# A change to a kernel

A Trainium2 kernel in raw Bass for eight cores. Each change is traced through the code before it is run; then its result is given, and at the end why.

## The inputs

From the reference program:

~~~python
D_MODEL = 1024
BATCH = 16
SEQ = 2048
DEPTH = 2
CHUNK = 64
N_MIXERS = 2
N_A = (DEPTH + 1) // 2
N_B = DEPTH // 2
CONV_W = 3
CONV_GROUPS = 16
HG_EXPAND = 128
HG_HEADS = D_MODEL // HG_EXPAND
HG_DV = D_MODEL // HG_HEADS
MEM_LEN = 256
X_HEADS = 4
X_HEAD_DIM = D_MODEL // X_HEADS
D_FF = ((8 * D_MODEL // 3 + 255) // 256) * 256
EPS = 1e-6
kernel_name = "hybrid_shortconv_hgrn2_memxattn"
def setup_inputs(seed: int = 0) -> dict:
    key = jax.random.key(seed)
    ks = jax.random.split(key, 24)
    d = D_MODEL
    def w(k, shape, fan_in):
        return jax.random.normal(k, shape, jnp.float32) * fan_in ** -0.5
    def gain(k, shape):
        return 1.0 + 0.02 * jax.random.normal(k, shape, jnp.float32)
    return {
        "x": jax.random.normal(ks[0], (BATCH, SEQ, d), jnp.float32),
        "mem": jax.random.normal(ks[1], (BATCH, MEM_LEN, d), jnp.float32),
        "norm_mix": gain(ks[2], (DEPTH, d)),
        "conv_w_in": w(ks[3], (N_A, d, 3 * d), d),
        "conv_w": w(ks[4], (N_A, CONV_W, d), CONV_W),
        "conv_w_out": w(ks[5], (N_A, d, d), d),
        "hgrn_w_in": w(ks[6], (N_B, d, 4 * d), d),
        "hgrn_w_out": w(ks[7], (N_B, d, d), d),
        "hgrn_norm": gain(ks[8], (N_B, d)),
        "hgrn_lb": 0.5 * jax.random.normal(ks[9], (DEPTH, d), jnp.float32),
        "norm_xattn": gain(ks[10], (DEPTH, d)),
        "norm_mem": gain(ks[11], (DEPTH, d)),
        "xattn_w_q": w(ks[12], (DEPTH, d, d), d),
        "xattn_w_kv": w(ks[13], (DEPTH, d, 2 * d), d),
        "xattn_w_o": w(ks[14], (DEPTH, d, d), d),
        "norm_ffn": gain(ks[15], (DEPTH, d)),
        "ffn_w_in": w(ks[16], (DEPTH, d, 2 * D_FF), d),
        "ffn_w_out": w(ks[17], (DEPTH, D_FF, d), D_FF),
        "final_norm": gain(ks[18], (d,)),
    }
~~~

## The kernel

This version passes the check below. Parts that the changes do not touch are left out, as marked.

~~~python
import numpy as np
from contextlib import ExitStack
import concourse.bass as bass
import concourse.mybir as mybir
from concourse.bass_utils import run_bass_kernel_spmd
F32 = mybir.dt.float32
BF16 = mybir.dt.bfloat16
U16 = mybir.dt.uint16
ALU = mybir.AluOpType
AF = mybir.ActivationFunctionType
AX = mybir.AxisListType
D = 1024
DFF = 2816
MEM = 256
EPS = 1e-6
NSLOT = 4
FFN_GROUPS = ((0, 8), (8, 8), (16, 6))
NU = 16
class Ledger:
    def __init__(self, nc, es, table):
        self.nc = nc
        self.es = es
        self.table = table
        self.count = {}
        self.at = {}
        self.bank = {}
        self.ends = {}
        self.sems = {}
    def sem(self, name):
        if name not in self.sems:
            self.sems[name] = self.es.enter_context(self.nc.semaphore("s_" + name))
        return self.sems[name]
    def inc(self, name, key, by=1):
        self.count[name] = self.count.get(name, 0) + by
        self.at[(name, key)] = self.count[name]
        return self.sem(name), by
    def value(self, name, key):
        return 1 if self.table is None else self.table.at[(name, key)]
    def bank_of(self, key):
        return 0 if self.table is None else self.table.bank[key]
    def end_of(self, k):
        return ("none", 0) if self.table is None else self.table.ends[k]
class Engine:
    def __init__(self, e, led):
        self.e = e
        self.led = led
        self.seen = {}
    def wait_ge(self, name, key):
        v = self.led.value(name, key)
        if v > self.seen.get(name, 0):
            self.seen[name] = v
            self.e.wait_ge(self.led.sem(name), v)
def ffn_pairs(gi):
    f0, nf = FFN_GROUPS[gi]
    return [f0 // 2 + q for q in range(nf // 2)]
# ... lines 56 to 78 left out
WEIGHTS = {n: i for i, n in enumerate(weight_blocks())}
def pack_weights(inputs):
    wp = np.zeros((len(WEIGHTS), 128, 8, 512), np.float32)
    for name, blocks in weight_blocks().items():
        j = WEIGHTS[name]
        for (wn, li, turned, r0, nkc, c0, ncol, dc) in blocks:
            w = inputs[wn][li].T if turned else inputs[wn][li]
            wp[j, :, :nkc, dc:dc + ncol] = w[r0:r0 + nkc * 128, c0:c0 + ncol].reshape(nkc, 128, ncol).transpose(1, 0, 2)
    return wp.reshape(len(WEIGHTS), 128, 8 * 512)
CST_NAMES = ["g_mix0", "g_xa0", "g_mem0", "g_ffn0", "g_mix1", "g_xa1", "g_mem1", "g_ffn1",
             "g_fin", "gn", "cw0", "cw1", "cw2", "lb0", "lb1"]
CST_OFF = {n: 8 * i for i, n in enumerate(CST_NAMES)}
NCST = 8 * len(CST_NAMES)
def _fm(v):
    return np.asarray(v, np.float32).reshape(8, 128).T
def pack_consts(inputs):
    parts = {"g_fin": inputs["final_norm"], "gn": inputs["hgrn_norm"][0],
             "lb0": inputs["hgrn_lb"][0], "lb1": inputs["hgrn_lb"][1]}
    for l in range(2):
        parts["g_mix%d" % l] = inputs["norm_mix"][l]
        parts["g_xa%d" % l] = inputs["norm_xattn"][l]
        parts["g_mem%d" % l] = inputs["norm_mem"][l]
        parts["g_ffn%d" % l] = inputs["norm_ffn"][l]
    for jj in range(3):
        parts["cw%d" % jj] = inputs["conv_w"][0][jj]
    return np.ascontiguousarray(np.concatenate([_fm(parts[n]) for n in CST_NAMES], axis=1))
def const_tables():
    s = np.arange(128)
    tri = (s[:, None] <= s[None, :]).astype(np.float32)
    return np.ascontiguousarray(np.concatenate([np.eye(128, dtype=np.float32), tri], axis=1))
def make_steps(NSEQ, NT):
    steps = []
    def add(kind, s, l, info, *uses):
        steps.append((kind, s, l, info, [(s, u) for u in uses]))
    def conv(s, m, tt):
        add("conv", s, 0, (m, tt), ("cin", m))
    def squares(s, l, name, tt, c0=0, c1=8):
        add("nsq", s, l, (name, tt, c0, c1))
    def sums(s, l, name, tt):
        add("nsum", s, l, (name, tt))
    def kv(l, k, d):
        add("kv", 0, l, (k, d), ("w" + k, l, d // 4))
    def hat(l, k, cb):
        add("hat", 0, l, (k, cb), ("wqT" if k == "k" else "wo", l, cb // 4))
    def out(s, l, name, p, nkc, tt):
        w = {"conv": ("cout", p), "xa": ("vhat", s, l, p)}.get(name) or ("fo", l, int(name[3:]), p)
        add("out", s, l, (name, p, nkc, tt), w)
    def closing_out(s, l, name, nkc, hook, first=None, ahead=False):
        for tt in range(NT):
            out(s, l, name, 0, nkc, tt)
            if tt == 0 and first is not None:
                add(first, s, l, None)
            if tt:
                sums(s, l, hook, tt - 1)
            early = ahead and tt in (1, 2)
            if early:
                squares(s + 1, 0, "mix0", tt - 1)
            else:
                squares(s, l, hook, tt, 0, 4)
            out(s, l, name, 1, nkc, tt)
            if early:
                sums(s + 1, 0, "mix0", tt - 1)
            squares(s, l, hook, tt, 0 if early else 4, 8)
    for s in range(NSEQ):
        if s == 0:
            squares(s, 0, "mix0", 0)
            sums(s, 0, "mix0", 0)
            conv(s, 0, 0)
            conv(s, 1, 0)
            squares(s, 0, "mix0", 1)
            sums(s, 0, "mix0", 1)
            conv(s, 0, 1)
            squares(s, 0, "mix0", 2)
            conv(s, 1, 1)
            sums(s, 0, "mix0", 2)
            conv(s, 2, 0)
            conv(s, 0, 2)
            conv(s, 1, 2)
# ... lines 157 to 232 left out
def emit(table, S, NSEQ):
    NT = S // 512
# ... lines 235 to 247 left out
    def piece_no(i, x=0):
        return place[steps[i][4][x]]
    nc = bass.Bass("TRN2", target_bir_lowering=False)
    xd = nc.dram_tensor("xT", [NSEQ, D, S], F32, kind="ExternalInput").ap()
    md = nc.dram_tensor("memT", [NSEQ, D, MEM], F32, kind="ExternalInput").ap()
    wpd = nc.dram_tensor("wp", [len(WEIGHTS), 128, 8 * 512], F32, kind="ExternalInput").ap()
    cstd = nc.dram_tensor("cst", [128, NCST], F32, kind="ExternalInput").ap()
    ctabd = nc.dram_tensor("ctab", [128, 256], F32, kind="ExternalInput").ap()
    od = nc.dram_tensor("outT", [NSEQ, D, S], F32, kind="ExternalOutput").ap()
    memd = nc.dram_tensor("memn1", [128, 8 * 512], BF16, kind="Internal").ap()
    hatd = nc.dram_tensor("hat", [2, 2, NSEQ, 2, 128, 8, 512], BF16, kind="Internal").ap()
    es = ExitStack()
    sb = lambda name, shape, dt: es.enter_context(nc.sbuf_tensor(name, shape, dt))
# ... lines 261 to 264 left out
    W = sb("work", [128, 46 * 256 + 16], F32)
    cst = sb("cst_sb", [128, NCST], F32)
    identb = sb("identb", [128, 128], BF16)
    onesb = sb("onesb", [128, 128], BF16)
# ... lines 269 to 276 left out
    PS = es.enter_context(nc.psum_tensor("ps", [128, 8 * 512], F32))
    led = Ledger(nc, es, table)
    inc = led.inc
    bank_of = led.bank_of
    def bank(b, n=1):
        return PS[:, b * 512:(b + n) * 512]
    def wf(k0, n):
        return W[:, int(k0 * 256):int(k0 * 256) + n]
    def wb(k0, n):
        return W[:, int(k0 * 256):int(k0 * 256) + n // 2].bitcast(BF16)
    def cc(name, c):
        o = CST_OFF[name] + c
        return cst[:, o:o + 1]
    def tsl(tt):
        return slice(tt * 512, (tt + 1) * 512)
    def nrm_early(key):
        return key[1] == "xa1" and key[2] < NT - 1
    def nrm_f_at(key):
        return (8 if nrm_early(key) else 36.0625) + 2 * (key[2] % 2)
    def nrm_q_at(key, c):
        if nrm_early(key):
            return 12 + c % 4
        return 40.0625 + c if c < 6 else (22 if key[1] in ("ffn0", "ffn1") else 34.0625) + c - 6
    def nrm_f(key):
        return wf(nrm_f_at(key), 512)
    def nrm_q(key, c):
        return wb(nrm_q_at(key, c), 512)
    MEMN_AT = (24, 0)
    STAGES = (2, 4)
    def memn(l, c, m0=0, n=512):
        if l == 1 and c >= 8:
            return aT[:, 6 + (c - 8) // 4, ((c - 8) % 4) * 512:((c - 8) % 4) * 512 + 512]
        return wb(MEMN_AT[l], 4096)[:, c * 512 + m0:c * 512 + m0 + n]
    def memraw(c):
        return wf(8, 4096)[:, c * 512:(c + 1) * 512]
    def kvT(d, m0, n):
        return wb(8, 4096)[:, d * 512 + m0:d * 512 + m0 + n]
    def stage(l, n):
        return wb(16 + 4 * (n % STAGES[l]), 2048)
    def hat_to(l, kv, n, h):
        if kv == "k":
            return stage(l, n).rearrange("p (s h m) -> p s h m", s=2, h=4)[:, :, h, :]
        return stage(l, n)[:, h * 512:(h + 1) * 512]
    def hat_from(l, kv, cb, h):
        ps = bank(bank_of(("hat", l, kv, cb, h)))
        return ps.rearrange("p (s m) -> p s m", s=2) if kv == "k" else ps
    def hat_no(kv, cb):
        return cb if kv == "k" else 8 + cb
    def xstage(tt, c):
        return wf(16 * tt, 4096)[:, c * 512:(c + 1) * 512]
    vcar = [wf(4, 514), wf(32, 514)]
    silu_buf = [wf(32, 512), wf(34, 512)]
    expP = [wb(24 + i, 512) for i in range(8)]
    hT_T = wf(0, 1024)
    h_qs = wf(4, 1024)
    h_L = wf(8, 1024)
    h_E = wf(12, 1024)
    h_v = [wb(16, 1024), wb(18, 1024)]
    h_q2 = [wb(20, 1024), wb(22, 1024)]
    h_k2 = wb(24, 1024)
    h_kT = wb(26, 1024)
    h_Am = wb(28, 1024)
    h_U = wf(30, 1024)
    h_Sd = wb(34, 1024)
    h_o2 = wb(36, 1024)
    h_y = wf(38, 1024)
    h_ri = wf(42, 1024)
    def blk(ap, i):
        return ap[:, i * 128:(i + 1) * 128]
    def half(ap, h):
        return ap[:, h * 512:(h + 1) * 512]
    def norm_src(key, c):
        s, name, tt = key
        if name == "mem":
            return memraw(c)
        if name == "mix0" and s > 0 and tt < 2:
            return xstage(tt, c)
        return xT[:, c, tsl(tt)]
    gname = {"mix0": "g_mix0", "mix1": "g_mix1", "xa0": "g_xa0", "xa1": "g_xa1", "ffn0": "g_ffn0",
             "ffn1": "g_ffn1", "fin": "g_fin"}
    def tensor_program(e):
        pe = Engine(e, led)
        ring = {"banks": list(range(8)), "n": 0, "freed": {}}
        def take(key, freed, b=None):
            if b is None:
                b = ring["banks"][ring["n"] % len(ring["banks"])]
                ring["n"] += 1
            if b in ring["freed"]:
                pe.wait_ge(*ring["freed"][b])
            ring["freed"][b] = freed
            led.bank[key] = b
            return bank(b)
        def piece(k):
            pe.wait_ge("slot%d" % (k % NSLOT), k)
            return slots[k % NSLOT]
        def norm_sums(key, b=None):
            ps = take(("nrm", key), ("nrm_ln", key), b)
            for c in range(8):
                pe.wait_ge("nrm_sq", (key, c))
                e.matmul(ps, lhsT=onesb[:], rhs=nrm_q(key, c), start=(c == 0),
                         stop=(c == 7)).then_inc(*inc("nrm_mm", (key, c)))
        def h_ready(s, ph, tt, kc):
            pe.wait_ge("nrm_h", ((s, ph, tt), kc))
        def conv(i, s, m, tt):
            slot = piece(piece_no(i))
            for sec in (2, 1, 0):
                freed = [("cv_a", (s, m, tt)), ("cv_v", (s, m, tt)), ("cv_u", (s, m, tt))][sec]
                ps = take(("conv", s, m, tt, sec), freed)
                for kc in range(8):
                    h_ready(s, "mix0", tt, kc)
                    mm = e.matmul(ps, lhsT=slot[:, kc, sec * 128:(sec + 1) * 128], rhs=hT[:, kc, tsl(tt)],
                                  start=(kc == 0), stop=(kc == 7))
                mm.then_inc(*inc("pe_conv", (s, m, tt, sec)))
            return "pe_conv", (s, m, tt, 0)
        def keys_values(i, l, kv, d):
            slot = piece(piece_no(i))
            j = d % 4
            if l == 0:
                pe.wait_ge("nrm_h", ((0, "mem", 0, 0), 7))
            else:
                pe.wait_ge("mld", 0)
            ps = take(("pkv", l, kv, d), ("pkv%d" % (d % 2), (l, kv, d)))
            for kc in range(8):
                mm = e.matmul(ps, lhsT=slot[:, kc, j * 128:(j + 1) * 128], rhs=memn(l, kc), start=(kc == 0), stop=(kc == 7))
            mm.then_inc(*inc("pe_pkv", (l, kv, d)))
            return "pe_pkv", (l, kv, d)
        def fold(i, l, kv, cb):
            slot = piece(piece_no(i))
            c = cb % 4
            for h in range(4):
                ps = take(("hat", l, kv, cb, h), ("hat%d" % (h % 2), (l, kv, cb, h)))
                for dk in range(2):
                    pe.wait_ge("pkv%d" % dk, (l, kv, 2 * h + dk))
                    if kv == "k":
                        mm = e.matmul(ps, lhsT=slot[:, 2 * h + dk, c * 128:(c + 1) * 128], rhs=kvT(2 * h + dk, 0, 512),
                                      start=(dk == 0), stop=(dk == 1))
                    else:
                        mm = e.matmul(ps, lhsT=kvT(2 * h + dk, c * 128, 128), rhs=slot[:, 2 * h + dk, :],
                                      start=(dk == 0), stop=(dk == 1))
                mm.then_inc(*inc("pe_hat", (l, kv, cb, h)))
            return "pe_hat", (l, kv, cb, 3)
        def out_tile(slot, s, l, name, p, nkc, tt):
            for mo in range(4):
                key = (s, l, name, p, tt, mo)
                ps = take(("out",) + key, ("o_x", key))
                for kc in range(nkc):
                    mm = e.matmul(ps, lhsT=slot[:, kc, mo * 128:(mo + 1) * 128], rhs=aT[:, kc, tsl(tt)],
                                  start=(kc == 0), stop=(kc == nkc - 1))
                mm.then_inc(*inc("pe_out", key))
        def out(i, s, l, info):
            name, p, nkc, tt = info
            slot = piece(piece_no(i))
            if name == "conv":
                pe.wait_ge("cv_a", (s, 7, tt))
            elif name == "xa":
                pe.wait_ge("sx_t", (s, l, 16 + 4 * tt + 3))
            else:
                pe.wait_ge("ff_a", (s, l, int(name[3:]), nkc - 1, tt))
            out_tile(slot, s, l, name, p, nkc, tt)
            return "pe_out", (s, l, name, p, tt, 3)
        def ffn_in(i, s, l, info):
            gi, lc0, tt = info
            slot = piece(piece_no(i))
            for l2 in range(2):
                key = (s, l, gi, lc0 + l2, tt)
                for ab in range(2):
                    ps = take(("ffn", key, ab), ("ff_s" if ab == 0 else "ff_a", key))
                    co = ab * 256 + l2 * 128
                    for kc in range(8):
                        h_ready(s, "ffn%d" % l, tt, kc)
                        mm = e.matmul(ps, lhsT=slot[:, kc, co:co + 128], rhs=hT[:, kc, tsl(tt)],
                                      start=(kc == 0), stop=(kc == 7))
                    mm.then_inc(*inc("pe_ffn", (key, ab)))
            return "pe_ffn", (key, 1)
        def turn(s, l, i):
            key = (s, l, i)
            ps = take(("tp", key), ("sx_t", key)).bitcast(BF16)
            pe.wait_ge("sx_n", key)
            for q in range(4):
                mm = e.transpose(blk(ps, q), blk(expP[i % 8], q), identb[:])
            mm.then_inc(*inc("pe_tp", key))
        def scores(st, s, l):
            for i in range(32):
# ... lines 460 to 463 left out
                for kc in range(8):
                    h_ready(s, "xa%d" % l, (i % 16) // 4, kc)
                    mm = e.matmul(ps, lhsT=hT[:, kc, i0:i0 + 128], rhs=slot[:, kc, :], start=(kc == 0), stop=(kc == 7))
                mm.then_inc(*inc("pe_sc", key))
                if i == 1:
                    norm_sums((s, "xa%d" % l, NT - 1))
# ... lines 470 to 473 left out
        def turns(s, l):
            for i in range(27, 32):
                turn(s, l, i)
        def hgrn(k0, s):
            def project(j, sec, h):
# ... lines 479 to 494 left out
                if h == 1:
                    mm.then_inc(*inc(name, (s, j)))
                    if tt == 3 and sec in (1, 3):
                        led.ends[k0 + 2 * g + sec // 2] = (name, (s, j))
            def turn_k(n):
                ps = take(("kT", s, n), ("d_kT", (s, n)), 4).bitcast(BF16)
                pe.wait_ge("d_k", (s, n))
                for b in range(4):
                    for h in range(2):
                        mm = e.transpose(blk(ps, 2 * b + h), blk(h_k2, 4 * h + b), identb[:])
                mm.then_inc(*inc("h_kT", (s, n)))
            def attend(n, h):
                ps = take(("A", s, n, h), ("d_m", (s, n, h)), 5 + h)
                pe.wait_ge("d_q", (s, n))
                for b in range(4):
                    c0 = (4 * h + b) * 128
                    mm = e.matmul(ps[:, b * 128 + 64:b * 128 + 128], lhsT=h_k2[:, c0:c0 + 128],
                                  rhs=h_q2[n % 2][:, c0 + 64:c0 + 128], start=(b == 0), stop=(b == 3))
                    if b == 0:
                        for x in range(4):
                            c1 = (4 * h + x) * 128
                            e.matmul(ps[0:64, x * 128:x * 128 + 64], lhsT=h_k2[:, c1:c1 + 64],
                                     rhs=h_q2[n % 2][:, c1:c1 + 64], start=False, stop=False)
                mm.then_inc(*inc("h_A", (s, n, h)))
            def outer(n, h):
                ps = take(("P", s, n, h), ("d_U", (s, n, h, 3)), 7 - h)
                pe.wait_ge("d_kT", (s, n))
                pe.wait_ge("a_v", (s, n))
                for b in range(4):
                    mm = e.matmul(blk(ps, b), lhsT=blk(h_kT, 2 * b + h), rhs=blk(h_v[n % 2], 2 * b + h),
                                  start=(b == 0), stop=(b == 3))
                mm.then_inc(*inc("h_P", (s, n, h)))
            def square_sums(n):
                pe.wait_ge("a_sq", (s, n))
                for h in range(2):
                    ps = take(("ss", s, n, h), ("a_rl", (s, n)), 4 + h)
                    mm = e.matmul(ps, lhsT=onesb[:], rhs=half(h_o2, h), start=True, stop=True)
                mm.then_inc(*inc("h_ss", (s, n)))
            def close(n):
                tt = n % 4
                for h in range(2):
                    ps = take(("O", s, n, h), ("d_y", (s, n)), 6 + h)
                    pe.wait_ge("d_m", (s, n, h))
                    for b in range(4):
                        mm = e.matmul(blk(ps, b), lhsT=blk(h_v[n % 2], 2 * b + h), rhs=blk(h_Am, 4 * h + b),
                                      start=(b == 0), stop=False)
                    for b in range(4):
                        if tt == 0 and b == 0:
                            continue
                        pe.wait_ge("p_Sd", (s, n, h, b))
                        mm = e.matmul(blk(ps, b), lhsT=blk(h_Sd, 4 * h + b), rhs=blk(h_q2[n % 2], 4 * h + b),
                                      start=False, stop=(b == 3))
                mm.then_inc(*inc("h_O", (s, n)))
            for j in range(NU):
                project(j, 0, 0)
# ... lines 550 to 572 left out
            n = NU - 1
            pe.wait_ge("d_f", (s, 12))
            out_tile(sl[0], s, 1, "hgrn", 0, 8, 0)
            turn_k(n)
# ... lines 577 to 581 left out
            square_sums(n - 1)
            pe.wait_ge("d_f", (s, 13))
            out_tile(sl[0], s, 1, "hgrn", 0, 8, 1)
            close(n)
            out_tile(sl[1], s, 1, "hgrn", 1, 8, 1)
            norm_sums((s, "xa1", 0))
            square_sums(n)
            pe.wait_ge("d_f", (s, 14))
            out_tile(sl[0], s, 1, "hgrn", 0, 8, 2)
            out_tile(sl[1], s, 1, "hgrn", 1, 8, 2)
            norm_sums((s, "xa1", 1))
            pe.wait_ge("d_f", (s, 15))
            out_tile(sl[0], s, 1, "hgrn", 0, 8, 3)
            led.ends[k0 + 8] = ("pe_out", (s, 1, "hgrn", 0, 3, 3))
# ... lines 596 to 598 left out
            ring["banks"] = list(range(8))
        pe.wait_ge("setup", 0)
        for i, (kind, s, l, info, _) in enumerate(steps):
            end = None
# ... lines 603 to 623 left out
    def scalar_program(e):
        act = Engine(e, led)
        chain = {}
        def norm_ready(key, c):
            s, name, tt = key
            if name == "mix0":
                if s > 0 and tt < 2:
                    act.wait_ge("xs%d" % tt, s)
                else:
                    act.wait_ge("xi%d_%d" % (tt, c // 2), s)
            elif name == "mem":
                act.wait_ge("mem", 0)
            else:
                stage_of = {"xa0": (0, "conv"), "xa1": (1, "hgrn"), "ffn0": (0, "xa"), "ffn1": (1, "xa"),
                            "mix1": (0, "ffn2"), "fin": (1, "ffn2")}[name]
                act.wait_ge("o_x", (s,) + stage_of + (c // 4, tt, c % 4))
        def norm_squares(key, cs):
            if key[1] == "xa1" and key[2] == NT - 1:
                act.wait_ge("d_f", (key[0], NU - 1))
            for c in cs:
                norm_ready(key, c)
                at = nrm_q_at(key, c)
                if at in chain:
                    act.wait_ge(*chain[at])
                chain[at] = ("nrm_mm", (key, c))
                e.activation(out=nrm_q(key, c), in_=norm_src(key, c), func=AF.Square).then_inc(*inc("nrm_sq", (key, c)))
        def norm_root(key):
            act.wait_ge("nrm_mm", (key, 7))
            at = nrm_f_at(key)
            if at in chain:
                act.wait_ge(*chain[at])
            chain[at] = ("nrm_h", ((0, "mem", 0, 1) if key[1] == "mem" else key, 7))
            r = nrm_f(key)
            e.activation(out=r, in_=bank(bank_of(("nrm", key))), func=AF.Ln, bias=EPS, scale=1.0 / D).then_inc(*inc("nrm_ln", key))
            act.wait_ge("nrm_ln", key)
            e.activation(out=r, in_=r, func=AF.Exp, scale=-0.5).then_inc(*inc("nrm_r", key))
        state = {"conv": [], "ffn": []}
        def conv(s, m, tt):
            k = (s, m, tt)
            done = state["conv"]
            two = done[-2] if len(done) > 1 else None
# ... lines 665 to 668 left out
            if two is not None:
                act.wait_ge("cv_a", two)
            e.activation(out=uz, in_=bank(bank_of(("conv",) + k + (2,))), func=AF.Copy).then_inc(*inc("cv_u", k))
            if tt > 0:
                act.wait_ge("cv_c", (s, m, tt - 1))
                e.activation(out=vb[:, 0:2], in_=car[:, 2 * m:2 * m + 2], func=AF.Copy).then_inc(*inc("cv_h", k))
            act.wait_ge("cv_v", k)
            e.activation(out=uz, in_=vb[:, 2:514], func=AF.Copy, scale=cc("cw2", m)).then_inc(*inc("cv_z2", k))
            if tt + 1 < NT:
                if tt > 0:
                    act.wait_ge("cv_h", k)
                e.activation(out=car[:, 2 * m:2 * m + 2], in_=vb[:, 512:514], func=AF.Copy).then_inc(*inc("cv_c", k))
        def keys_values(l, kv, d):
            if d % 2 == 0:
                act.wait_ge("pe_pkv", (l, kv, d))
                e.activation(out=kvT(d, 0, 512), in_=bank(bank_of(("pkv", l, kv, d))), func=AF.Copy).then_inc(*inc("pkv0", (l, kv, d)))
        def fold(l, kv, cb):
            n = hat_no(kv, cb)
            if n >= STAGES[l]:
                act.wait_ge("st%d" % (n % STAGES[l]), (l, n - STAGES[l]))
            for h in (0, 2):
                act.wait_ge("pe_hat", (l, kv, cb, h))
                e.activation(out=hat_to(l, kv, n, h), in_=hat_from(l, kv, cb, h), func=AF.Copy,
                             scale=1.0 / 16.0 if kv == "k" else 1.0).then_inc(*inc("hat0", (l, kv, cb, h)))
        def ffn_in(s, l, info):
            gi, lc0, tt = info
            for l2 in range(2):
                key = (s, l, gi, lc0 + l2, tt)
                done = state["ffn"]
                act.wait_ge("pe_ffn", (key, 0))
                if len(done) >= 2:
                    act.wait_ge("ff_a", done[-2])
                done.append(key)
                e.activation(out=silu_buf[l2], in_=bank(bank_of(("ffn", key, 0))), func=AF.Silu).then_inc(*inc("ff_s", key))
        def scores(s, l):
            norm_root((s, "xa%d" % l, NT - 1))
# ... lines 705 to 715 left out
        def hgrn(s):
            def exps(n):
                act.wait_ge("d_an", (s, n))
                if n >= 1:
                    act.wait_ge("d_k", (s, n - 1))
                e.activation(out=h_E, in_=h_L, func=AF.Exp, scale=-1.0).then_inc(*inc("a_en", (s, n)))
                e.activation(out=dco[:, 8 * (n % 2):8 * (n % 2) + 8], in_=dl[:], func=AF.Exp).then_inc(*inc("a_d", (s, n)))
                act.wait_ge("a_en", (s, n))
                e.activation(out=h_L, in_=h_L, func=AF.Exp).then_inc(*inc("a_eb", (s, n)))
            def gates(j):
                g, tt = j // 4, j % 4
                act.wait_ge("h_f", (s, j))
                if j >= 1:
                    act.wait_ge("d_k", (s, j - 1))
                e.activation(out=hT_T, in_=bank(0, 2), func=AF.Tanh, scale=0.5).then_inc(*inc("a_T", (s, j)))
                act.wait_ge("h_q", (s, j))
                if j >= 1:
                    act.wait_ge("d_q", (s, j - 1))
                e.activation(out=h_qs, in_=bank(2, 2), func=AF.Silu).then_inc(*inc("a_qs", (s, j)))
                act.wait_ge("h_g", (s, j))
                e.activation(out=aT[:, 2 * g:2 * g + 2, tsl(tt)], in_=bank(0, 2).rearrange("p (h t) -> p h t", h=2),
                             func=AF.Silu).then_inc(*inc("a_og", (s, j)))
            def logs(j):
                g = j // 4
                act.wait_ge("a_T", (s, j))
                for h in range(2):
                    c = 2 * g + h
                    last = e.activation(out=half(h_L, h), in_=half(hT_T, h), func=AF.Ln, scale=lbt[:, c:c + 1], bias=lbt[:, 8 + c:9 + c])
                last.then_inc(*inc("a_ln", (s, j)))
            def values(j):
                act.wait_ge("h_v", (s, j))
                e.activation(out=h_v[j % 2], in_=bank(2, 2), func=AF.Copy).then_inc(*inc("a_v", (s, j)))
            def roots(n):
                act.wait_ge("h_ss", (s, n))
                if n >= 1:
                    act.wait_ge("d_f", (s, n - 1))
                e.activation(out=h_ri, in_=bank(4, 2), func=AF.Ln, bias=EPS, scale=1.0 / 128.0).then_inc(*inc("a_rl", (s, n)))
                act.wait_ge("a_rl", (s, n))
                e.activation(out=h_ri, in_=h_ri, func=AF.Exp, scale=-0.5).then_inc(*inc("a_r", (s, n)))
            def squares(n):
                act.wait_ge("h_O", (s, n))
                e.activation(out=h_o2, in_=bank(6, 2), func=AF.Square).then_inc(*inc("a_sq", (s, n)))
            if s == 0:
                for n in range(12, 16):
# ... lines 760 to 785 left out
        for kind, s, l, info, _ in steps:
# ... lines 787 to 796 left out
            elif kind == "lb":
                act.wait_ge("lb_d", 0)
                e.activation(out=lbt[:, 16:24], in_=lbt[:, 24:32], func=AF.Sigmoid).then_inc(*inc("lb_s", 0))
            elif kind == "ffn_in":
                ffn_in(s, l, info)
            elif kind == "scores":
                scores(s, l)
            elif kind == "hgrn":
                hgrn(s)
    def vector_program(e):
        dve = Engine(e, led)
        def norm_apply(key, cs=range(8)):
            s, name, tt = key
            dst = xT if name == "fin" else hT
            dve.wait_ge("nrm_r", key)
            for c in cs:
                e.scalar_tensor_tensor(out=dst[:, c, tsl(tt)], in0=norm_src(key, c), scalar=cc(gname[name], c), in1=nrm_f(key),
                                       op0=ALU.mult, op1=ALU.mult).then_inc(*inc("nrm_h", (key, c)))
        def memory_apply(l, c0):
            key = (0, "mem", 0)
            dve.wait_ge("nrm_r", key)
            for c in range(c0, c0 + 4):
                e.scalar_tensor_tensor(out=memn(l, c + 8 * l), in0=memraw(c), scalar=cc("g_mem%d" % l, c), in1=nrm_f(key),
                                       op0=ALU.mult, op1=ALU.mult).then_inc(*inc("nrm_h", (key + (l,), c)))
        state = {"conv": []}
        def conv(s, m, tt):
            k = (s, m, tt)
            done = state["conv"]
            two = done[-2] if len(done) > 1 else None
            i = len(done) % 2
            done.append(k)
            vb, uz = vcar[i], wf(2 * i, 512)
            if two is not None:
                dve.wait_ge("cv_z2", two)
# ... lines 831 to 842 left out
                dve.wait_ge("cv_h", k)
            e.scalar_tensor_tensor(out=uz, in0=vb[:, 1:513], scalar=cc("cw1", m), in1=uz, op0=ALU.mult,
                                   op1=ALU.add).then_inc(*inc("cv_z1", k))
            dve.wait_ge("cv_z1", k)
            e.scalar_tensor_tensor(out=uz, in0=vb[:, 0:512], scalar=cc("cw0", m), in1=uz, op0=ALU.mult,
                                   op1=ALU.add).then_inc(*inc("cv_z0", k))
            dve.wait_ge("cv_z0", k)
            dve.wait_ge("pe_conv", k + (0,))
            if s == 0 and m == 6:
                dve.wait_ge("mst", 0)
            e.tensor_tensor(out=aT[:, m, tsl(tt)], in0=bank(bank_of(("conv",) + k + (0,))), in1=uz,
                            op=ALU.mult).then_inc(*inc("cv_a", k))
        def keys_values(l, kv, d):
            if d % 2:
                dve.wait_ge("pe_pkv", (l, kv, d))
                e.tensor_copy(out=kvT(d, 0, 512), in_=bank(bank_of(("pkv", l, kv, d)))).then_inc(*inc("pkv1", (l, kv, d)))
        def fold(l, kv, cb):
            n = hat_no(kv, cb)
            if n >= STAGES[l]:
                dve.wait_ge("st%d" % (n % STAGES[l]), (l, n - STAGES[l]))
            for h in (1, 3):
                dve.wait_ge("pe_hat", (l, kv, cb, h))
                e.tensor_scalar(out=hat_to(l, kv, n, h), in0=hat_from(l, kv, cb, h), scalar1=1.0 / 16.0 if kv == "k" else 1.0,
                                scalar2=None, op0=ALU.mult).then_inc(*inc("hat1", (l, kv, cb, h)))
        def add_tile(s, l, name, p, tt):
            for mo in range(4):
                key = (s, l, name, p, tt, mo)
                dve.wait_ge("pe_out", key)
                ca = p * 4 + mo
                if name == "conv":
                    dve.wait_ge("xi%d_%d" % (tt, ca // 2), s)
                e.tensor_tensor(out=xT[:, ca, tsl(tt)], in0=bank(bank_of(("out",) + key)), in1=xT[:, ca, tsl(tt)],
                                op=ALU.add).then_inc(*inc("o_x", key))
        def ffn_in(s, l, info):
            gi, lc0, tt = info
            for l2 in range(2):
                key = (s, l, gi, lc0 + l2, tt)
                dve.wait_ge("pe_ffn", (key, 1))
                dve.wait_ge("ff_s", key)
                e.tensor_tensor(out=aT[:, lc0 + l2, tsl(tt)], in0=bank(bank_of(("ffn", key, 1))), in1=silu_buf[l2],
                                op=ALU.mult).then_inc(*inc("ff_a", key))
        def place_turned(s, l, i):
            key = (s, l, i)
            p, i0 = i // 16, (i % 16) * 128
            dve.wait_ge("pe_tp", key)
            e.tensor_copy(out=aT[:, 4 * p:4 * p + 4, i0:i0 + 128],
                          in_=bank(bank_of(("tp", key))).bitcast(BF16)[:, 0:512].rearrange("p (c t) -> p c t", c=4)).then_inc(*inc("sx_t", key))
        def scores(s, l):
            def top(i):
                key = (s, l, i)
                dve.wait_ge("pe_sc", key)
                if i >= 8:
                    dve.wait_ge("sx_e", (s, l, i - 8))
                e.tensor_reduce(out=sml[:, 6 * (i % 8):6 * (i % 8) + 2], in_=bank(bank_of(("sc", key))).rearrange("p (h m) -> p h m", h=2),
                                axis=AX.X, op=ALU.max, negate=True).then_inc(*inc("sx_m", key))
            def weigh(i):
                key = (s, l, i)
                c0 = 6 * (i % 8)
                dve.wait_ge("sx_e", key)
                e.reciprocal(out=sml[:, c0 + 4:c0 + 6], in_=sml[:, c0 + 2:c0 + 4]).then_inc(*inc("sx_r", key))
                dve.wait_ge("sx_r", key)
                for hh in range(2):
                    pr = expP[i % 8][:, hh * 256:(hh + 1) * 256]
                    last = e.tensor_scalar(out=pr, in0=pr, scalar1=sml[:, c0 + 4 + hh:c0 + 5 + hh], scalar2=None, op0=ALU.mult)
                last.then_inc(*inc("sx_n", key))
# ... lines 908 to 916 left out
        def turns(s, l):
            for i in range(27, 32):
                place_turned(s, l, i)
        def hgrn(s):
            if s == 0:
                for n in range(12, 16):
                    dve.wait_ge("st%d" % (n % 4), (1, n))
            e.memset(wf(28, 512), 0.0).then_inc(*inc("d_z", s))
            mid4 = mid[:].rearrange("p (h b) -> p h b", h=2)
            dl4 = dl[:].rearrange("p (h b) -> p h b", h=2)
# ... lines 927 to 947 left out
            def finish(n):
                g = n // 4
                tt = n % 4
                dve.wait_ge("a_sq", (s, n))
                dve.wait_ge("a_og", (s, n))
                if n >= 1:
                    dve.wait_ge("d_f", (s, n - 1))
                for h in range(2):
                    last = e.scalar_tensor_tensor(out=half(h_y, h), in0=bank(6 + h), scalar=cc("gn", 2 * g + h),
                                                  in1=aT[:, 2 * g + h, tsl(tt)], op0=ALU.mult, op1=ALU.mult)
                last.then_inc(*inc("d_y", (s, n)))
            def closing(n):
                g, tt = n // 4, n % 4
                dve.wait_ge("d_y", (s, n))
                dve.wait_ge("a_r", (s, n))
                e.tensor_tensor(out=aT[:, 2 * g:2 * g + 2, tsl(tt)], in0=h_y.rearrange("p (h t) -> p h t", h=2),
                                in1=h_ri.rearrange("p (h t) -> p h t", h=2), op=ALU.mult).then_inc(*inc("d_f", (s, n)))
            def decay(n):
                g = n // 4
                dve.wait_ge("a_en", (s, n))
                dve.wait_ge("a_T", (s, n))
                e.scalar_tensor_tensor(out=h_k2, in0=hT_T, scalar=1.0, in1=h_E, op0=ALU.subtract, op1=ALU.mult).then_inc(*inc("d_k", (s, n)))
                dve.wait_ge("a_eb", (s, n))
                dve.wait_ge("a_qs", (s, n))
                for h in range(2):
                    c = 2 * g + h
                    last = e.scalar_tensor_tensor(out=half(h_q2[n % 2], h), in0=half(h_qs, h), scalar=lbt[:, 16 + c:17 + c],
                                                  in1=half(h_L, h), op0=ALU.mult, op1=ALU.mult)
                last.then_inc(*inc("d_q", (s, n)))
            def turned(n):
                dve.wait_ge("h_kT", (s, n))
                e.tensor_copy(out=h_kT, in_=bank(4).bitcast(BF16)).then_inc(*inc("d_kT", (s, n)))
            def masks(n):
                dve.wait_ge("d_z", s)
                m4 = maskb[:].bitcast(U16).unsqueeze(1).to_broadcast([128, 4, 128])
                if n >= 1:
                    dve.wait_ge("h_O", (s, n - 1))
                for h in range(2):
                    dve.wait_ge("h_A", (s, n, h))
                    e.copy_predicated(half(h_Am, h).rearrange("p (b t) -> p b t", b=4), m4,
                                      bank(5 + h).rearrange("p (b t) -> p b t", b=4)).then_inc(*inc("d_m", (s, n, h)))
            def states(n):
                tt = n % 4
                if tt > 0:
                    dve.wait_ge("a_d", (s, n))
                for h in range(2):
                    dve.wait_ge("h_P", (s, n, h))
                    ps = bank(7 - h)
                    for b in range(4):
# ... lines 997 to 1008 left out
                        e.scalar_tensor_tensor(out=u, in0=before, scalar=dco[:, dc:dc + 1], in1=blk(ps, b), op0=ALU.mult,
                                               op1=ALU.add).then_inc(*inc("d_U", (s, n, h, b)))
            for j in range(NU):
                if j >= 3:
# ... lines 1013 to 1044 left out
        e.memset(dl[:], 0.0)
        e.memset(onesb[:], 1.0).then_inc(*inc("setup", 0))
        dve.wait_ge("cst0", 0)
        def tables():
            dve.wait_ge("cst1", 0)
            e.tensor_copy(out=identb[:], in_=wf(28, 128))
            e.tensor_copy(out=maskb[:], in_=wf(28.5, 128))
        def bounds():
            o0, o1 = CST_OFF["lb0"], CST_OFF["lb1"]
            e.tensor_tensor(out=lbt[:, 24:32], in0=cst[:, o0:o0 + 8], in1=cst[:, o1:o1 + 8], op=ALU.subtract).then_inc(*inc("lb_d", 0))
            dve.wait_ge("lb_s", 0)
            e.tensor_scalar(out=lbt[:, 0:8], in0=lbt[:, 16:24], scalar1=0.5, scalar2=None, op0=ALU.mult)
            e.tensor_scalar(out=lbt[:, 8:16], in0=lbt[:, 16:24], scalar1=-0.5, scalar2=1.0, op0=ALU.mult, op1=ALU.add).then_inc(*inc("lb_1", 0))
            dve.wait_ge("lb_1", 0)
            e.tensor_scalar(out=lbt[:, 16:24], in0=lbt[:, 16:24], scalar1=-0.5, scalar2=None, op0=ALU.mult).then_inc(*inc("lb_2", 0))
        for kind, s, l, info, _ in steps:
            if kind == "conv":
                conv(s, *info)
            elif kind == "kv":
                keys_values(l, *info)
            elif kind == "hat":
                fold(l, *info)
            elif kind == "memap":
                memory_apply(l, *info)
            elif kind == "nsum" and info[0] != "mem":
                norm_apply((s,) + info)
                if (s,) + info == (0, "mix0", 0):
                    tables()
            elif kind == "lb":
                bounds()
            elif kind == "out":
                name, p, _, tt = info
                add_tile(s, l, name, p, tt)
            elif kind == "ffn_in":
                ffn_in(s, l, info)
            elif kind == "scores":
                scores(s, l)
            elif kind == "turns":
                turns(s, l)
            elif kind == "hgrn":
                hgrn(s)
    def gpsimd_program(e):
        pool = Engine(e, led)
        state = {"issued": 0}
        def fetch(upto):
            while state["issued"] < min(upto, len(stream)):
# ... lines 1091 to 1095 left out
                if name[0] in ("khat", "vhat"):
                    kv, l = name[0][0], name[2]
                    for x in range(STAGES[l]):
                        n = hat_no(kv, 8 - STAGES[l] + x)
                        pool.wait_ge("st%d" % (n % STAGES[l]), (l, n))
                    src = hatd[0 if kv == "k" else 1, name[2], name[1], name[3]]
                    dma = e.dma_start(out=slot[:], in_=src)
# ... lines 1103 to 1105 left out
                else:
                    dma = e.dma_start(out=slot[:].rearrange("p a b -> p (a b)"), in_=wpd[WEIGHTS[name]])
                dma.then_inc(*inc("slot%d" % (k % NSLOT), k, 16))
                state["issued"] += 1
        def hgrn(k0, s):
# ... lines 1111 to 1135 left out
        for i, (kind, s, _, _, _) in enumerate(steps):
# ... lines 1137 to 1140 left out
    def sync_program(e):
        sp = Engine(e, led)
        def load_x(s, tt):
            for cp in range(4):
                e.dma_start(out=xT[:, 2 * cp:2 * cp + 2, tsl(tt)],
                            in_=xd[s, cp * 256:(cp + 1) * 256, tsl(tt)].rearrange("(c p) t -> p c t", p=128)).then_inc(*inc("xi%d_%d" % (tt, cp), s, 16))
        def store_hat(l, kv, cb):
# ... lines 1148 to 1154 left out
                                in_=stage(l, n)[:, s * 1024:(s + 1) * 1024].rearrange("p (g m) -> p g m", g=2)).then_inc(*inc(st, (l, n), 16))
            else:
                p, c = cb // 4, cb % 4
                dst = hatd[1, l, c // 2, p].rearrange("p (h x) m -> p h x m", x=2)[:, :, c % 2, :]
                e.dma_start(out=dst, in_=stage(l, n).rearrange("p (h m) -> p h m", h=4)).then_inc(*inc(st, (l, n), 16))
        e.dma_start(out=cst[:], in_=cstd).then_inc(*inc("cst0", 0, 16))
        load_x(0, 0)
        e.dma_start(out=wf(28, 256), in_=ctabd).then_inc(*inc("cst1", 0, 16))
        sp.wait_ge("slot1", 1)
        load_x(0, 1)
        load_x(0, 2)
        sp.wait_ge("slot2", 2)
        load_x(0, 3)
        sp.wait_ge("slot3", 3)
        for s in range(NSEQ):
            e.dma_start(out=wf(8, 4096).rearrange("p (c m) -> p c m", c=8)[:, :, s * MEM:(s + 1) * MEM],
                        in_=md[s].rearrange("(c p) m -> p c m", p=128)).then_inc(*inc("mem", 0, 16))
        for kind, s, l, info, _ in steps:
            if kind == "memap" and (l, info) == (1, (4,)):
                sp.wait_ge("nrm_h", ((0, "mem", 0, 1), 7))
                e.dma_start(out=memd, in_=aT[:, 6:8, :].rearrange("p a t -> p (a t)")).then_inc(*inc("mst", 0, 16))
            elif kind == "hat":
                store_hat(l, *info)
            elif kind == "nsum" and s == 0 and info == ("ffn0", NT - 1):
                sp.wait_ge("mst", 0)
                sp.wait_ge("cv_a", (0, 7, NT - 1))
                e.dma_start(out=wb(MEMN_AT[1], 4096), in_=memd).then_inc(*inc("mld", 0, 16))
            elif kind == "nsum" and info == ("ffn1", NT - 1) and s + 1 < NSEQ:
                sp.wait_ge("nrm_h", ((s, "ffn1", NT - 1), 7))
                for tt in range(2):
                    e.dma_start(out=wf(16 * tt, 4096).rearrange("p (c t) -> p c t", c=8),
                                in_=xd[s + 1, :, tsl(tt)].rearrange("(c p) t -> p c t", p=128)).then_inc(*inc("xs%d" % tt, s + 1, 16))
            elif kind == "nsum" and info[0] == "fin":
# ... lines 1188 to 1191 left out
                for cp in range(4):
                    sp.wait_ge("nrm_h", ((s, "fin", tt), 2 * cp + 1))
                    e.dma_start(out=od[s, cp * 256:(cp + 1) * 256, tsl(tt)].rearrange("(c p) t -> p c t", p=128),
                                in_=xT[:, 2 * cp:2 * cp + 2, tsl(tt)]).then_inc(*inc("out%d" % tt, (s, cp), 16))
# ... lines 1196 to 1199 left out
        for tt in range(NT):
# ... lines 1201 to 1209 left out
def build_program(S, NSEQ):
    _, counted = emit(None, S, NSEQ)
    return emit(counted, S, NSEQ)[0]
_CACHE = {}
def kernel(**inputs):
    inputs = {k: np.asarray(v) for k, v in inputs.items()}
    x = inputs["x"]
    B, S, _ = x.shape
# ... lines 1218 to 1235 left out
~~~

## The check

Each version is built for the chip and then run in the instruction-level simulator with its race detector on. The run must end, and the outputs must be finite and agree with the reference within bounds. A version can fail by a data race, a semaphore race, a deadlock, NaN or inf, wrong values, a read of memory that it has not written, or a refusal by the build. The simulator fills memory that was never written with NaN and refuses most reads of bytes that still belong to an earlier tile.

## Change 1, to the kernel above

~~~diff
--- before.py
+++ after.py
@@ -135,10 +135,14 @@
                 squares(s + 1, 0, "mix0", tt - 1)
             else:
                 squares(s, l, hook, tt, 0, 4)
+                if hook != "xa0":
+                    add("nadd", s, l, (hook, tt))
             out(s, l, name, 1, nkc, tt)
             if early:
                 sums(s + 1, 0, "mix0", tt - 1)
-            squares(s, l, hook, tt, 0 if early else 4, 8)
+                squares(s, l, hook, tt, 0, 4)
+                add("nadd", s, l, (hook, tt))
+            squares(s, l, hook, tt, 4, 8)
     for s in range(NSEQ):
         if s == 0:
             squares(s, 0, "mix0", 0)
@@ -296,23 +300,32 @@
     def nrm_q_at(key, c):
         if nrm_early(key):
             return 12 + c % 4
+        if nrm_paired(key):
+            lo = 21 if key[1] in ("ffn0", "ffn1") else 33.0625
+            return {"sum": 44.0625, 4: 45.0625, 5: lo + 1, 6: lo + 2, 7: lo}[c]
         return 40.0625 + c if c < 6 else (22 if key[1] in ("ffn0", "ffn1") else 34.0625) + c - 6
+    def nrm_paired(key):
+        return key[1] in ("ffn0", "ffn1", "mix1", "fin")
+    def nrm_part(key, i):
+        return wf(40.0625 + 2 * i, 512)
     def nrm_f(key):
         return wf(nrm_f_at(key), 512)
     def nrm_q(key, c):
         return wb(nrm_q_at(key, c), 512)
-    MEMN_AT = (24, 0)
+    MEMN_AT = (24.0625, 0)
+    KVT_AT = (8.0625, 8)
+    STAGE_AT = (16.0625, 16)
     STAGES = (2, 4)
     def memn(l, c, m0=0, n=512):
         if l == 1 and c >= 8:
             return aT[:, 6 + (c - 8) // 4, ((c - 8) % 4) * 512:((c - 8) % 4) * 512 + 512]
         return wb(MEMN_AT[l], 4096)[:, c * 512 + m0:c * 512 + m0 + n]
     def memraw(c):
-        return wf(8, 4096)[:, c * 512:(c + 1) * 512]
-    def kvT(d, m0, n):
-        return wb(8, 4096)[:, d * 512 + m0:d * 512 + m0 + n]
+        return wf(8.0625, 4096)[:, c * 512:(c + 1) * 512]
+    def kvT(l, d, m0, n):
+        return wb(KVT_AT[l], 4096)[:, d * 512 + m0:d * 512 + m0 + n]
     def stage(l, n):
-        return wb(16 + 4 * (n % STAGES[l]), 2048)
+        return wb(STAGE_AT[l] + 4 * (n % STAGES[l]), 2048)
     def hat_to(l, kv, n, h):
         if kv == "k":
             return stage(l, n).rearrange("p (s h m) -> p s h m", s=2, h=4)[:, :, h, :]
@@ -324,9 +337,9 @@
         return cb if kv == "k" else 8 + cb
     def xstage(tt, c):
         return wf(16 * tt, 4096)[:, c * 512:(c + 1) * 512]
-    vcar = [wf(4, 514), wf(32, 514)]
+    vcar = [W[:, 1024 + 514 * i:1024 + 514 * (i + 1)] for i in range(2)]
     silu_buf = [wf(32, 512), wf(34, 512)]
-    expP = [wb(24 + i, 512) for i in range(8)]
+    expP = [wb(25 + i, 512) for i in range(8)]
     hT_T = wf(0, 1024)
     h_qs = wf(4, 1024)
     h_L = wf(8, 1024)
@@ -371,9 +384,12 @@
             return slots[k % NSLOT]
         def norm_sums(key, b=None):
             ps = take(("nrm", key), ("nrm_ln", key), b)
-            for c in range(8):
-                pe.wait_ge("nrm_sq", (key, c))
-                e.matmul(ps, lhsT=onesb[:], rhs=nrm_q(key, c), start=(c == 0),
+            for c in (("sum", 4, 5, 6, 7) if nrm_paired(key) else range(8)):
+                if c == "sum":
+                    pe.wait_ge("nrm_add", (key, 3))
+                else:
+                    pe.wait_ge("nrm_sq", (key, c))
+                e.matmul(ps, lhsT=onesb[:], rhs=nrm_q(key, c), start=(c in ("sum", 0)),
                          stop=(c == 7)).then_inc(*inc("nrm_mm", (key, c)))
         def h_ready(s, ph, tt, kc):
             pe.wait_ge("nrm_h", ((s, ph, tt), kc))
@@ -408,10 +424,10 @@
                 for dk in range(2):
                     pe.wait_ge("pkv%d" % dk, (l, kv, 2 * h + dk))
                     if kv == "k":
-                        mm = e.matmul(ps, lhsT=slot[:, 2 * h + dk, c * 128:(c + 1) * 128], rhs=kvT(2 * h + dk, 0, 512),
+                        mm = e.matmul(ps, lhsT=slot[:, 2 * h + dk, c * 128:(c + 1) * 128], rhs=kvT(l, 2 * h + dk, 0, 512),
                                       start=(dk == 0), stop=(dk == 1))
                     else:
-                        mm = e.matmul(ps, lhsT=kvT(2 * h + dk, c * 128, 128), rhs=slot[:, 2 * h + dk, :],
+                        mm = e.matmul(ps, lhsT=kvT(l, 2 * h + dk, c * 128, 128), rhs=slot[:, 2 * h + dk, :],
                                       start=(dk == 0), stop=(dk == 1))
                 mm.then_inc(*inc("pe_hat", (l, kv, cb, h)))
             return "pe_hat", (l, kv, cb, 3)
@@ -637,16 +653,25 @@
                 stage_of = {"xa0": (0, "conv"), "xa1": (1, "hgrn"), "ffn0": (0, "xa"), "ffn1": (1, "xa"),
                             "mix1": (0, "ffn2"), "fin": (1, "ffn2")}[name]
                 act.wait_ge("o_x", (s,) + stage_of + (c // 4, tt, c % 4))
+        def claim(at, freed):
+            if at in chain:
+                act.wait_ge(*chain[at])
+            chain[at] = freed
         def norm_squares(key, cs):
             if key[1] == "xa1" and key[2] == NT - 1:
                 act.wait_ge("d_f", (key[0], NU - 1))
             for c in cs:
                 norm_ready(key, c)
-                at = nrm_q_at(key, c)
-                if at in chain:
-                    act.wait_ge(*chain[at])
-                chain[at] = ("nrm_mm", (key, c))
-                e.activation(out=nrm_q(key, c), in_=norm_src(key, c), func=AF.Square).then_inc(*inc("nrm_sq", (key, c)))
+                if nrm_paired(key) and c < 4:
+                    if c == 0:
+                        claim(44.0625, ("nrm_mm", (key, "sum")))
+                    for at in (0, 1):
+                        claim(40.0625 + 2 * (c > 0) + at, ("nrm_add", (key, max(c, 1) if c else 3)))
+                    dst = nrm_part(key, int(c > 0))
+                else:
+                    claim(nrm_q_at(key, c), ("nrm_mm", (key, c)))
+                    dst = nrm_q(key, c)
+                e.activation(out=dst, in_=norm_src(key, c), func=AF.Square).then_inc(*inc("nrm_sq", (key, c)))
         def norm_root(key):
             act.wait_ge("nrm_mm", (key, 7))
             at = nrm_f_at(key)
@@ -681,7 +706,7 @@
         def keys_values(l, kv, d):
             if d % 2 == 0:
                 act.wait_ge("pe_pkv", (l, kv, d))
-                e.activation(out=kvT(d, 0, 512), in_=bank(bank_of(("pkv", l, kv, d))), func=AF.Copy).then_inc(*inc("pkv0", (l, kv, d)))
+                e.activation(out=kvT(l, d, 0, 512), in_=bank(bank_of(("pkv", l, kv, d))), func=AF.Copy).then_inc(*inc("pkv0", (l, kv, d)))
         def fold(l, kv, cb):
             n = hat_no(kv, cb)
             if n >= STAGES[l]:
@@ -812,6 +837,13 @@
             for c in cs:
                 e.scalar_tensor_tensor(out=dst[:, c, tsl(tt)], in0=norm_src(key, c), scalar=cc(gname[name], c), in1=nrm_f(key),
                                        op0=ALU.mult, op1=ALU.mult).then_inc(*inc("nrm_h", (key, c)))
+        def norm_add(key):
+            for i in range(1, 4):
+                dve.wait_ge("nrm_sq", (key, i))
+                if i > 1:
+                    dve.wait_ge("nrm_add", (key, i - 1))
+                e.tensor_tensor(out=nrm_q(key, "sum") if i == 3 else nrm_part(key, 0), in0=nrm_part(key, 0), in1=nrm_part(key, 1),
+                                op=ALU.add).then_inc(*inc("nrm_add", (key, i)))
         def memory_apply(l, c0):
             key = (0, "mem", 0)
             dve.wait_ge("nrm_r", key)
@@ -855,7 +887,7 @@
         def keys_values(l, kv, d):
             if d % 2:
                 dve.wait_ge("pe_pkv", (l, kv, d))
-                e.tensor_copy(out=kvT(d, 0, 512), in_=bank(bank_of(("pkv", l, kv, d)))).then_inc(*inc("pkv1", (l, kv, d)))
+                e.tensor_copy(out=kvT(l, d, 0, 512), in_=bank(bank_of(("pkv", l, kv, d)))).then_inc(*inc("pkv1", (l, kv, d)))
         def fold(l, kv, cb):
             n = hat_no(kv, cb)
             if n >= STAGES[l]:
@@ -1070,6 +1102,8 @@
                 norm_apply((s,) + info)
                 if (s,) + info == (0, "mix0", 0):
                     tables()
+            elif kind == "nadd":
+                norm_add((s,) + info)
             elif kind == "lb":
                 bounds()
             elif kind == "out":
@@ -1167,7 +1201,7 @@
         load_x(0, 3)
         sp.wait_ge("slot3", 3)
         for s in range(NSEQ):
-            e.dma_start(out=wf(8, 4096).rearrange("p (c m) -> p c m", c=8)[:, :, s * MEM:(s + 1) * MEM],
+            e.dma_start(out=wf(8.0625, 4096).rearrange("p (c m) -> p c m", c=8)[:, :, s * MEM:(s + 1) * MEM],
                         in_=md[s].rearrange("(c p) m -> p c m", p=128)).then_inc(*inc("mem", 0, 16))
         for kind, s, l, info, _ in steps:
             if kind == "memap" and (l, info) == (1, (4,)):
~~~

### Trace

1. The diff, hunk by hunk. Offsets are in units of 256 fp32 columns of `W`, which is 46*256+16 = 11792 columns and so ends at 46.0625.
 - `closing_out`: new `nadd` step after squares 0..3 of a hook. `xa0` is excluded. The early branch splits its 0..8 squares around the `nadd`.
 - `nrm_q_at`, `nrm_paired`, `nrm_part`: for ffn0, ffn1, mix1 and fin, part 0 at 40.0625, part 1 at 42.0625, sum at 44.0625, c4 at 45.0625, and c5 to c7 at lo+1, lo+2, lo.
 - `MEMN_AT`, `KVT_AT`, `STAGE_AT`, `memraw`: the layer-0 addresses move by 0.0625.
 - `vcar` becomes columns 1024..1538 and 1538..2052. `expP` starts at 25.
 - `norm_sums`: five matmuls for paired keys, the first waiting on the new semaphore `nrm_add`.
 - `kvT` gains `l` in fold (PE) and in both `keys_values`.
 - ACT: `claim` and paired squares. DVE: `norm_add` and its dispatch. SP: the mem load goes to 8.0625.

2. Bounds first. Part 1 covers 42.0625..44.0625, sum covers 44.0625..45.0625, and c4 covers 45.0625..46.0625 (column 11792). That is exactly the end of `W`. `nrm_f` occupies 36.0625..40.0625, just below part 0. For mix1 and fin, c7, c5 and c6 cover 33.0625..36.0625, touching `nrm_f` without overlap. For ffn they cover 21..24. Every .0625 start is 16 columns, an integer, and exact as a float dictionary key.

3. Does the sum hold the right four squares? `norm_squares` writes c=0 to part 0 and c=1 to part 1. `norm_add` i=1 waits `nrm_sq` (key,1), which by count on one ACT semaphore also covers c=0, and sets part0 += part1. ACT c=2 claims 42.0625, where c=1 left `("nrm_add", (key, 1))`, so it overwrites part 1 only after that read. i=2 waits `nrm_sq` 2 and `nrm_add` 1. c=3 waits `nrm_add` 2. i=3 waits `nrm_sq` 3 and `nrm_add` 2, and writes `nrm_q(key, "sum")` in bf16. The same-engine RAW on part 0, which the Trainium skill's VectorE page calls unsafe without a semaphore, is closed by `dve.wait_ge("nrm_add", (key, i - 1))`.

4. Does PSUM accumulation start correctly? PE runs "sum",4,5,6,7. `start=(c in ("sum", 0))` is true only for the first, and `stop=(c == 7)` only for the last. `norm_root` waits `(key, 7)`, which still exists. PE waits `nrm_add` 3 before reading the sum. Eight squares enter the total with none doubled.

5. Is reuse between keys ordered? c=0 claims 44.0625 (releasing on `nrm_mm` sum) and also 40.0625 and 41.0625 (on `nrm_add` 3). DVE writes the sum only after `nrm_sq` 3, which ACT issues after those claims. A middle trip is fin tt=1 with mix0 of s=1, tt=0, in the early branch. mix0 c=0..3 find `nrm_add` of fin tt=0. c=4 finds `nrm_mm` sum, c=5 finds `nrm_mm` 4, c=6 at 34.0625 finds fin c=5, and c=7 at 35.0625 finds fin c=6. Fin tt=1 then waits mix0's `nrm_mm` for the same offsets, 43.0625 included, since c=1 claims both halves. No half of a part is left unclaimed.

6. Could ACT and DVE wait on each other? ACT c=2 needs DVE's `nadd`. DVE's work ahead of it is `out` p=0, `turns` at tt 0, and `norm_apply` of tt-1. The last needs `norm_root` of tt-1, which precedes these squares in ACT's stream. Squares 0..3 need `o_x` with c//4 = 0, from p=0, already ahead in DVE order. PE's p=1 outputs follow its `norm_sums` of tt-1, whose `nrm_add` is also earlier. In the early branch both mix0 steps precede the fin squares on all engines. At tt=3 the closing sums follow every `nadd`. No cycle appears.

7. `vcar[1]` now occupies 6.008..8.016, below `memraw`'s 8.0625 start (column 2052 against 2064). It lies inside `xstage(0)`, chunk 3. Could a conv of s=1 overwrite x before it is read? DVE's writes follow `pe_conv`, whose matmuls wait `h_ready` for all eight chunks of tt 0, and that `nrm_h` follows both the square and the apply reads. It also lies under `memn(1)` at 0..8. The `mld` load waits `cv_a` (0,7,3), and `cv_h` waits the earlier carry copy on ACT. The omitted conv lines are not guessed at.

8. Layer-0 memory buffers: `memraw` 8.0625..24.0625, `kvT(0)` 8.0625..16.0625, stages to 24.0625, `memn(0)` 24.0625..32.0625. All move together, the DMA destination included, so the overlaps keep their relative chunks. The table at 28..29 is read by `tables()` on DVE before DVE's memory applies reach it. Every printed `kvT` call passes `l`, so writer and reader use one base.

9. `expP[7]` is now 32..33, inside `silu_buf[0]` at 32..34. Does a Silu overwrite a probability tile awaiting its transpose? The Silu waits `pe_ffn`, and PE issues that after `turns`. The TensorE page states matmuls complete in program order, so transpose 31 is finished. In the other direction, DVE's `sx_m` for later scores follows the last `ff_a`. After hgrn, the half of `h_U` at 32..34 has its reads behind `p_Sd` and `d_U`, which PE's `close` waits on before the scores. `expP[0]` at 25 clears stage 1's end of 24.0625. The ffn squares at 21..24 stay clear of 25..33 while `turns` still runs.

10. mix1 and fin c=7 at 33.0625 lie in `silu_buf[0]`. ACT waits `o_x` of ffn2, a DVE add behind every `ff_a` on the strict FIFO DVE queue, so the reads are finished. ffn squares at 21 also lie in layer-0 stage 1. The `st` waits before the vhat fetch close that store, since ffn0's `o_x` depends on vhat. Before `xs1` writes 16..32, SP waits `nrm_h` of ffn1, so those squares are consumed. `h_y` and `h_ri` over the parts follow the mix1 sums, hence the adds.

11. Operands: `norm_add` takes two fp32 SBUF inputs on partitions 0..127, one quadrant start, which VectorE allows. The bf16 output goes to SBUF, and the matmul reads bf16 with `onesb` as before. Rounding one sum of four squares to bf16 costs no more relative error than rounding each.

12. Forecast: no fault follows from the printed lines. The riskiest access is part 1's reuse within one key, closed by the claim of `nrm_add` (key, 1) and (key, 2). Next is `expP[7]` against `silu_buf[0]`, closed by the `pe_ffn` wait. Residual doubt lies in step order inside the omitted parts of `make_steps`. The version is expected to pass.

Verdict before the run: it passes the check (chance of passing: 85 in 100).

### Result

The version passed the check.

## Why change 1 passed

A near version failed with a data race:

~~~text
RaceCondition: Single-core race (core 0)
WRITE(work) without proper synchronization with prior op READ(work) that updates s_st1 to 192, but this WRITE only waited on s_st1 >= 176. The prior op is SDMA packets on HWDGE queue of SP (qSPDynamicHW) engines 0,1,2,3,4,5,6,7,8,9,10,11,12,13,14,15 (#44 on engine 0).
Prior Instruction I-34182 :  SP DMACopy out=[dt.bfloat16@hat_set+5767680:[[1024, 512], [1, 1], [1, 512]]] in=[dt.bfloat16@work_set+10272:[[23584, 128], [512, 4], [1, 512]]] queue=qSPDynamicHW mode=Copy oob_is_err=True cce_op=AluOpType.bypass single_packet=False ant_dge_precooked=False  update:S[s_st1]+=16
[cut]
~~~

From that version to this one:

~~~diff
--- before.py
+++ after.py
@@ -340,5 +340,5 @@
     vcar = [W[:, 1024 + 514 * i:1024 + 514 * (i + 1)] for i in range(2)]
     silu_buf = [wf(32, 512), wf(34, 512)]
-    expP = [wb(24 + i, 512) for i in range(8)]
+    expP = [wb(25 + i, 512) for i in range(8)]
     hT_T = wf(0, 1024)
     h_qs = wf(4, 1024)
~~~

The easiest place to break was the border between layer-0 stage 1 and `expP[0]`. `STAGE_AT = (16.0625, 16)` puts `stage(0, 1)` at 20.0625 to 24.0625 in units of 256 fp32 columns. The near version kept `expP` at `wb(24 + i, 512)`, so `expP[0]` began 16 columns, or 32 bf16 elements, before that stage ended. `wb(25 + i, 512)` starts clear of it.

The message fits. Its read begins at bf16 element 10272 of `work_set`, and 10272 / 512 = 20.0625. It spans 2048 elements, up to 12320, while the old `expP[0]` began at 12288. Its destination, `hat_set+5767680`, is 11 blocks of 524288 plus 512, which is the vhat store for l = 0, cb = 7, so n = 15. That store raises `s_st1` to 192. The write had waited only for 176, the count of n = 13, which `fold` waits for before refilling the stage. The writer is not named; likely it is ACT's write of `expP[0]` in the left-out `scores` lines.

The khat fetch waits only for n = 6 and 7, so nothing printed orders the first probabilities after the last vhat store. The rule, from the code and the message, is that a buffer whose later writes are not ordered after a store must not share bytes with the store's source.

On a chip. No chip run of this version is shown, and a pass in the simulator leaves that open.

The trace in hindsight. The forecast was right. Step 9 decided it with "expP[0] at 25 clears stage 1's end of 24.0625", which is exactly the near version's fault, though it did not say that no wait stood behind that gap.

Step 7 is false in "inside `xstage(0)`, chunk 3": `vcar[1]` is columns 1538 to 2052 and chunk 3 ends at 2048, so four columns fall in chunk 4. Step 10 is false in "lie in `silu_buf[0]`": c=7 covers 33.0625 to 34.0625, so its last 16 columns lie in `silu_buf[1]`. Step 7's "lies under `memn(1)` at 0..8" misses the same four columns: `memn(1)` ends at column 2048, so they fall at the start of `kvT(1)`, whose layer-1 writes come after the `mld` wait. These conclusions still hold, since the waits cited cover those bytes too.

Step 7 and step 9's `h_U` argument leaned on left-out lines. The pass settles in the simulator the doubt over step order in `make_steps`.

To carry over. When a change shifts buffers of a hand-packed work area by a fraction of a unit, recompute each neighbour's end against the next start. Where they touch, check whether the new writer waits for the last DMA store from the old buffer, not just an earlier one.
